# Filler matmuls on the tensor engine at the idle spots of four stages

A Trainium2 kernel in raw Bass, reviewed for correctness before it was run.

## The reference

~~~python
import math
import jax, jax.numpy as jnp
from jax import lax
import numpy as np
D_MODEL = 1024
BATCH = 1
SEQ = 512
DEPTH = 2
CTX_LEN = 256
GRID_W = 64
DEEPNORM_ALPHA = (2.0 * DEPTH) ** 0.25
DEEPNORM_BETA = (8.0 * DEPTH) ** -0.25
LN_EPS = 1e-6
SSD_HEAD_DIM = 64
D_SSD = D_MODEL
SSD_HEADS = D_SSD // SSD_HEAD_DIM
SSD_GROUPS = 4
SSD_HPG = SSD_HEADS // SSD_GROUPS
SSD_STATE = 128
SSD_CHUNK = 128
CONV_W = 5
CONV_CH = D_SSD + 2 * SSD_GROUPS * SSD_STATE
POOL_GROUPS = 4
POOL_CH = D_MODEL // 8
POOL_WINDOWS = (2, 4, 8, 16)
POOL_OUT = D_MODEL // POOL_GROUPS
PEER_HEADS = 8
N_KEYS = 128
N_EXPERTS = N_KEYS * N_KEYS
PEER_TOPK = 16
PEER_QDIM = 256
D_HALF = PEER_QDIM // 2
PEER_BLOCK = 128
COL_B = D_SSD
COL_C = COL_B + SSD_GROUPS * SSD_STATE
COL_DTF = COL_C + SSD_GROUPS * SSD_STATE
COL_DTB = COL_DTF + SSD_HEADS
SCAN_COLS = COL_DTB + SSD_HEADS
COL_Z = SCAN_COLS
COL_POOL = COL_Z + D_SSD
COL_GP = COL_POOL + POOL_GROUPS * POOL_CH
COL_GS = COL_GP + D_MODEL
W_IN_COLS = COL_GS + D_MODEL
kernel_name = "hybrid_pool_ssd_peer_diffusion_block"
def layer_norm(x, g, b):
    xf = x.astype(jnp.float32)
    mu = jnp.mean(xf, axis=-1, keepdims=True)
    var = jnp.mean(jnp.square(xf - mu), axis=-1, keepdims=True)
    return ((xf - mu) * lax.rsqrt(var + LN_EPS) * g + b).astype(x.dtype)
def depthwise_conv(u, w, b):
    out = lax.conv_general_dilated(
        u, w[:, None, :], window_strides=(1,),
        padding=[(CONV_W // 2, CONV_W // 2)],
        dimension_numbers=("NWC", "WIO", "NWC"),
        feature_group_count=u.shape[-1])
    return out + b
def box_mean(u, w):
    L = u.shape[1]
    lo_off = w // 2
    hi_off = w - 1 - lo_off
    uf = u.astype(jnp.float32)
    cs = jnp.concatenate([jnp.zeros_like(uf[:, :1]), jnp.cumsum(uf, axis=1)], axis=1)
    t = jnp.arange(L)
    lo = jnp.maximum(t - lo_off, 0)
    hi = jnp.minimum(t + hi_off, L - 1)
    cnt = (hi - lo + 1).astype(jnp.float32).reshape((1, L) + (1,) * (u.ndim - 2))
    return ((cs[:, hi + 1] - cs[:, lo]) / cnt).astype(u.dtype)
def pool_branch(u, pool_w, pool_scale, on_grid):
    b, L, _ = u.shape
    ug = u.reshape(b, L, POOL_GROUPS, POOL_CH)
    outs = []
    for gi, w in enumerate(POOL_WINDOWS):
        ui = ug[:, :, gi]
        if on_grid:
            rows = L // GRID_W
            grid = box_mean(ui.reshape(b, rows, GRID_W, POOL_CH), w)
            grid = jnp.swapaxes(box_mean(jnp.swapaxes(grid, 1, 2), w), 1, 2)
            pooled = grid.reshape(b, L, POOL_CH)
        else:
            pooled = box_mean(ui, w)
        outs.append(pooled - ui)
    mixed = jnp.stack(outs, axis=2)
    y = jnp.einsum("blgc,gco->blgo", mixed, pool_w).reshape(b, L, D_MODEL)
    return y * pool_scale
def ssd_prepare(proj_scan, conv_w, conv_b):
    b, L, _ = proj_scan.shape
    xbc = jax.nn.silu(depthwise_conv(proj_scan[..., :COL_DTF], conv_w, conv_b))
    xh = xbc[..., :D_SSD].reshape(b, L, SSD_GROUPS, SSD_HPG, SSD_HEAD_DIM)
    bm = xbc[..., COL_B:COL_C].reshape(b, L, SSD_GROUPS, SSD_STATE)
    cm = xbc[..., COL_C:COL_DTF].reshape(b, L, SSD_GROUPS, SSD_STATE)
    dt_f = proj_scan[..., COL_DTF:COL_DTB].reshape(b, L, SSD_GROUPS, SSD_HPG)
    dt_b = proj_scan[..., COL_DTB:SCAN_COLS].reshape(b, L, SSD_GROUPS, SSD_HPG)
    return xh, bm, cm, dt_f, dt_b
def ssd_scan(xh, bm, cm, dt_raw, a_log, dt_bias, h0, reverse, with_output):
    if reverse:
        xh, bm, cm, dt_raw = [jnp.flip(t, 1) for t in (xh, bm, cm, dt_raw)]
    b, L = xh.shape[:2]
    nc = L // SSD_CHUNK
    dt = jax.nn.softplus(dt_raw + dt_bias.reshape(SSD_GROUPS, SSD_HPG))
    a = -jnp.exp(a_log.reshape(SSD_GROUPS, SSD_HPG))
    chunk = lambda t: t.reshape((b, nc, SSD_CHUNK) + t.shape[2:])
    xc, bc, cc, dtc = chunk(xh), chunk(bm), chunk(cm), chunk(dt)
    a_cum = jnp.cumsum(dtc * a, axis=2)
    decay_to_end = jnp.exp(a_cum[:, :, -1:] - a_cum)
    states = jnp.einsum("bcsgn,bcsgrp->bcgrpn", bc, (decay_to_end * dtc)[..., None] * xc)
    chunk_decay = jnp.exp(a_cum[:, :, -1])
    def step(h, inp):
        s, d = inp
        return d[..., None, None] * h + s, h
    h_last, h_in = lax.scan(step, h0, (jnp.moveaxis(states, 1, 0), jnp.moveaxis(chunk_decay, 1, 0)))
    if not with_output:
        return None, h_last
    h_in = jnp.moveaxis(h_in, 0, 1)
    seg = a_cum[:, :, :, None] - a_cum[:, :, None, :]
    lower = (jnp.arange(SSD_CHUNK)[:, None] >= jnp.arange(SSD_CHUNK)[None, :])[None, None, :, :, None, None]
    decay = jnp.exp(jnp.where(lower, seg, -jnp.inf))
    cb = jnp.einsum("bclgn,bcsgn->bclsg", cc, bc)
    wgt = cb[..., None] * decay * dtc[:, :, None]
    y = jnp.einsum("bclsgr,bcsgrp->bclgrp", wgt, xc)
    y = y + jnp.einsum("bclgn,bcgrpn->bclgrp", cc, h_in) * jnp.exp(a_cum)[..., None]
    y = y.reshape(b, L, SSD_GROUPS, SSD_HPG, SSD_HEAD_DIM)
    if reverse:
        y = jnp.flip(y, 1)
    return y, h_last
def bidir_ssd(xh, bm, cm, dt_f, dt_b, a_log, dt_bias, h0_f, h0_b, with_output):
    y_f, h_f = ssd_scan(xh, bm, cm, dt_f, a_log[0], dt_bias[0], h0_f, False, with_output)
    y_b, h_b = ssd_scan(xh, bm, cm, dt_b, a_log[1], dt_bias[1], h0_b, True, with_output)
    y = y_f + y_b if with_output else None
    return y, h_f, h_b
def ssd_finish(y, xh, z, d_skip, norm_g, w_ssd_out):
    b, L = y.shape[:2]
    y = y + d_skip.reshape(SSD_GROUPS, SSD_HPG)[..., None] * xh
    yg = (y.reshape(b, L, D_SSD) * jax.nn.silu(z)).astype(jnp.float32)
    yg = yg.reshape(b, L, SSD_GROUPS, D_SSD // SSD_GROUPS)
    yg = yg * lax.rsqrt(jnp.mean(yg * yg, axis=-1, keepdims=True) + LN_EPS)
    y = (yg.reshape(b, L, D_SSD) * norm_g).astype(z.dtype)
    return y @ w_ssd_out
def mixer_out(proj, y_ssd, xh, d_skip, norm_g, w_ssd_out, pool_w, pool_scale, w_o, on_grid):
    y_pool = pool_branch(proj[..., COL_POOL:COL_GP], pool_w, pool_scale, on_grid)
    y_s = ssd_finish(y_ssd, xh, proj[..., COL_Z:COL_POOL], d_skip, norm_g, w_ssd_out)
    merged = (jax.nn.sigmoid(proj[..., COL_GP:COL_GS]) * y_pool
              + jax.nn.sigmoid(proj[..., COL_GS:W_IN_COLS]) * y_s)
    return merged @ w_o
def peer(h, w_q, sub_keys, u_tab, v_tab):
    b, L, _ = h.shape
    q = (h @ w_q).reshape(b, L, PEER_HEADS, 2, D_HALF)
    scores = jnp.einsum("blhtd,htkd->blhtk", q, sub_keys)
    sv, si = lax.top_k(scores, PEER_TOPK)
    n_cand = PEER_TOPK * PEER_TOPK
    cand_s = (sv[..., 0, :, None] + sv[..., 1, None, :]).reshape(b, L, PEER_HEADS, n_cand)
    cand_i = (si[..., 0, :, None] * N_KEYS + si[..., 1, None, :]).reshape(b, L, PEER_HEADS, n_cand)
    top_s, pos = lax.top_k(cand_s, PEER_TOPK)
    idx = jnp.take_along_axis(cand_i, pos, axis=-1)
    gate = jax.nn.softmax(top_s.astype(jnp.float32), axis=-1).astype(h.dtype)
    n_tok = b * L
    n_sel = PEER_HEADS * PEER_TOPK
    nb = n_tok // PEER_BLOCK
    xb = h.reshape(nb, PEER_BLOCK, D_MODEL)
    ib = idx.reshape(nb, PEER_BLOCK, n_sel)
    gb = gate.reshape(nb, PEER_BLOCK, n_sel)
    def experts(args):
        xt, it, gt = args
        act = jax.nn.gelu(jnp.einsum("tkd,td->tk", u_tab[it], xt))
        return jnp.einsum("tk,tkd->td", gt * act, v_tab[it])
    out = lax.map(experts, (xb, ib, gb))
    return out.reshape(b, L, D_MODEL)
def setup_inputs(seed: int = 0) -> dict:
    key = jax.random.key(seed)
    ks = jax.random.split(key, 24)
    D = D_MODEL
    nrm = lambda k, shape, s: jax.random.normal(k, shape, jnp.float32) * s
    x = nrm(ks[0], (BATCH, SEQ, D), 1.0)
    c = nrm(ks[1], (BATCH, D), 1.0)
    ctx = nrm(ks[2], (BATCH, CTX_LEN, D), 1.0)
    c_ctx = nrm(ks[3], (D,), 1.0)
    w_mod = nrm(ks[4], (DEPTH, D, 6 * D), 0.5 * D ** -0.5)
    b_mod = nrm(ks[5], (DEPTH, 6 * D), 0.01)
    w_in = nrm(ks[6], (DEPTH, D, W_IN_COLS), D ** -0.5)
    conv_w = nrm(ks[7], (DEPTH, CONV_W, CONV_CH), CONV_W ** -0.5)
    conv_b = nrm(ks[8], (DEPTH, CONV_CH), 0.01)
    a_log = jnp.log(jax.random.uniform(ks[9], (DEPTH, 2, SSD_HEADS), jnp.float32, 1.0, 16.0))
    dt0 = jnp.exp(jax.random.uniform(ks[10], (DEPTH, 2, SSD_HEADS), jnp.float32,
                                     math.log(1e-3), math.log(1e-1)))
    dt_bias = dt0 + jnp.log(-jnp.expm1(-dt0))
    d_skip = 1.0 + nrm(ks[11], (DEPTH, SSD_HEADS), 0.1)
    ssd_norm_g = 1.0 + nrm(ks[12], (DEPTH, D_SSD), 0.1)
    w_ssd_out = nrm(ks[13], (DEPTH, D_SSD, D), D_SSD ** -0.5)
    pool_w = nrm(ks[14], (DEPTH, POOL_GROUPS, POOL_CH, POOL_OUT), POOL_CH ** -0.5)
    pool_scale = 1.0 + nrm(ks[15], (DEPTH, D), 0.1)
    w_o = nrm(ks[16], (DEPTH, D, D), DEEPNORM_BETA * D ** -0.5)
    ln_g = 1.0 + nrm(ks[17], (DEPTH, 2, D), 0.1)
    ln_b = nrm(ks[18], (DEPTH, 2, D), 0.01)
    w_q = nrm(ks[19], (DEPTH, D, PEER_HEADS * PEER_QDIM), D ** -0.5)
    sub_keys = nrm(ks[20], (DEPTH, PEER_HEADS, 2, N_KEYS, D_HALF), D_HALF ** -0.5)
    u_tab = nrm(ks[21], (DEPTH, N_EXPERTS, D), D ** -0.5)
    v_tab = nrm(ks[22], (DEPTH, N_EXPERTS, D), DEEPNORM_BETA)
    return {"x": x, "c": c, "ctx": ctx, "c_ctx": c_ctx, "w_mod": w_mod, "b_mod": b_mod,
            "w_in": w_in, "conv_w": conv_w, "conv_b": conv_b, "a_log": a_log, "dt_bias": dt_bias,
            "d_skip": d_skip, "ssd_norm_g": ssd_norm_g, "w_ssd_out": w_ssd_out, "pool_w": pool_w,
            "pool_scale": pool_scale, "w_o": w_o, "ln_g": ln_g, "ln_b": ln_b, "w_q": w_q,
            "sub_keys": sub_keys, "u_tab": u_tab, "v_tab": v_tab}
def reference(x, c, ctx, c_ctx, w_mod, b_mod, w_in, conv_w, conv_b, a_log, dt_bias, d_skip,
              ssd_norm_g, w_ssd_out, pool_w, pool_scale, w_o, ln_g, ln_b, w_q, sub_keys, u_tab, v_tab):
    D = D_MODEL
    silu_c = jax.nn.silu(c)
    silu_cc = jax.nn.silu(c_ctx)
    for l in range(DEPTH):
        last = l == DEPTH - 1
        mod = (silu_c @ w_mod[l] + b_mod[l])[:, None, :]
        sh1, sc1, g1, sh2, sc2, g2 = jnp.split(mod, 6, axis=-1)
        n_ctx_cols = 2 * D if last else 6 * D
        mod_c = silu_cc @ w_mod[l][:, :n_ctx_cols] + b_mod[l][:n_ctx_cols]
        mods_c = jnp.split(mod_c, n_ctx_cols // D)
        hc = ctx * (1 + mods_c[1]) + mods_c[0]
        proj_c = hc @ (w_in[l][:, :SCAN_COLS] if last else w_in[l])
        xh_c, b_c, c_c, dtf_c, dtb_c = ssd_prepare(proj_c[..., :SCAN_COLS], conv_w[l], conv_b[l])
        h0 = jnp.zeros((ctx.shape[0], SSD_GROUPS, SSD_HPG, SSD_HEAD_DIM, SSD_STATE), ctx.dtype)
        y_c, hf_c, hb_c = bidir_ssd(xh_c, b_c, c_c, dtf_c, dtb_c, a_log[l], dt_bias[l], h0, h0, not last)
        h = x * (1 + sc1) + sh1
        proj = h @ w_in[l]
        xh, bm, cm, dtf, dtb = ssd_prepare(proj[..., :SCAN_COLS], conv_w[l], conv_b[l])
        y, _, _ = bidir_ssd(xh, bm, cm, dtf, dtb, a_log[l], dt_bias[l], hf_c, hb_c, True)
        mix = mixer_out(proj, y, xh, d_skip[l], ssd_norm_g[l], w_ssd_out[l], pool_w[l], pool_scale[l],
                        w_o[l], True)
        x = layer_norm(DEEPNORM_ALPHA * x + g1 * mix, ln_g[l, 0], ln_b[l, 0])
        h2 = x * (1 + sc2) + sh2
        x = layer_norm(DEEPNORM_ALPHA * x + g2 * peer(h2, w_q[l], sub_keys[l], u_tab[l], v_tab[l]),
                       ln_g[l, 1], ln_b[l, 1])
        if not last:
            mix_c = mixer_out(proj_c, y_c, xh_c, d_skip[l], ssd_norm_g[l], w_ssd_out[l], pool_w[l],
                              pool_scale[l], w_o[l], False)
            ctx = layer_norm(DEEPNORM_ALPHA * ctx + mods_c[2] * mix_c, ln_g[l, 0], ln_b[l, 0])
            h2c = ctx * (1 + mods_c[4]) + mods_c[3]
            ctx = layer_norm(DEEPNORM_ALPHA * ctx
                             + mods_c[5] * peer(h2c, w_q[l], sub_keys[l], u_tab[l], v_tab[l]),
                             ln_g[l, 1], ln_b[l, 1])
    return x
_drawn_inputs = setup_inputs
def setup_inputs(seed=0):
    import zlib
    import numpy as np
    out = dict(_drawn_inputs(seed))
    spreads = {}
    factors = {'ctx': 8.0,
     'c_ctx': 8.0,
     'b_mod': 4.752,
     'conv_b': 8.0,
     'd_skip': 90.797,
     'ssd_norm_g': 4.957,
     'pool_scale': 4.925}
    for name, (base, spread) in spreads.items():
        noise = np.random.default_rng([zlib.crc32(name.encode()), seed]).standard_normal(out[name].shape)
        drawn = base * np.exp(spread * noise) if base else spread * noise
        out[name] = __import__('jax').numpy.asarray(drawn.astype(out[name].dtype))
    for name, factor in factors.items():
        out[name] = (out[name] * factor).astype(out[name].dtype)
    return out
~~~

## The kernel before

This version passed the check below.

Parts that the change does not touch are left out, as marked.

~~~python
from contextlib import ExitStack
import numpy as np
import concourse.bass as bass
from concourse import mybir
F32 = mybir.dt.float32
U32 = mybir.dt.uint32
F32R = mybir.dt.float32r
ALU = mybir.AluOpType
ACT = mybir.ActivationFunctionType
AX_X = mybir.AxisListType.X
LATENT, CONTEXT = 0, 1
P = 128
D = 1024
KT = D // P
DEPTH = 2
SEQ, CTX_LEN, GRID_W = 512, 256, 64
ALPHA = (2.0 * DEPTH) ** 0.25
EPS = 1e-6
HEADS, HEAD_DIM, GROUPS = 16, 64, 4
HPG = HEADS // GROUPS
GW = HPG * HEAD_DIM
CONV_W = 5
SCAN_TILES = 16
X_TILES, B_TILES = 8, 4
POOL_WINDOWS = (2, 4, 8, 16)
PEER_HEADS, N_KEYS, TOPK = 8, 128, 16
N_EXPERTS = N_KEYS * N_KEYS
COL_DT, COL_Z = 2048, 2080
COL_POOL = COL_Z + D
BANK = 512
WIDE = 256
PC_CONV, PC_BIAS, PC_SCALE, PC_NORM, PC_N = 0, 80, 96, 104, 112
HR_ALOG, HR_BIAS, HR_SKIP, HR_N = 0, 32, 64, 80
W_SCAN, W_Z, W_POOL, W_GP, W_GS, W_SSD, W_O, W_Q, W_MOD = 0, 8, 12, 14, 18, 22, 26, 30, 38
N_MOD = 6 * D // WIDE
N_WIDE = W_MOD + N_MOD
WIDE_SLOTS = 3
HI_SLOTS = 2
YT = (6, 7, 0, 1)
HALVES = (slice(0, KT // 2), slice(KT // 2, KT))
SBUF_FREE = 16512
RING = 8
NJ = 2
QUAD = P // NJ
RANKS = 16 // NJ
PAD = 8
NEG = -3.0e38
A_HT, A_XTOK, A_BT, A_CT, A_BTOK, A_ZS, A_HIN, A_SCR, A_ROWS = 0, 4096, 8192, 10240, 12288, 14336, 18432, 24576, 32000
A_TMP = A_HIN + 4096
A_NORM = A_SCR + 2048
ARENA = A_ROWS + PC_N + HR_N + KT * 32 + 16 + 4 * 288 + 480 - 200
PRE_WORDS = {2: 7200 + 96, 4: 512 + 64 + 16 + 96 + 256}
PRE_BLOCKS = {2: 22, 4: 6}
class Bag:
    pass
class Signal:
    def __init__(self, k, name):
        self.sem = k.ctx.enter_context(k.nc.semaphore(name))
# ... lines 59 to 63 left out
def setup(nc, ctx, io):
# ... lines 65 to 98 left out
    k.ps = ctx.enter_context(nc.psum_tensor("banks", [P, 8, BANK], F32))
# ... lines 100 to 227 left out
    unit = unit or k.nc.gpsimd
    for n in range(k.next_cut, last + 1):
        for half, rows in enumerate(HALVES):
            engine.wait_ge(k.wide_rounded.sem, 2 * (n - k.cut0) + half + 1)
            unit.tensor_tensor(k.wide_lo[:, n % WIDE_SLOTS, rows], k.wide[:, n % WIDE_SLOTS, rows],
                               k.wide_hi[:, n % HI_SLOTS, rows].bitcast(F32), ALU.subtract) \
                .then_inc(k.wide_cut.sem, 1)
    k.next_cut = max(k.next_cut, last + 1)
def take_wide(k, pe, n):
    if n > k.taken:
        k.taken, k.second_half = n, 2 * (n - k.cut0) + 2
        pe.wait_ge(k.wide_cut.sem, k.second_half - 1)
    return k.wide_hi[:, n % HI_SLOTS], k.wide_lo[:, n % WIDE_SLOTS]
def signal_used(k, matmul):
    if k.used_up:
        matmul.then_inc(k.wide_used.sem, k.used_up)
        k.used_up = 0
def finish_used(k, pe):
    if k.used_up:
        pe.drain().then_inc(k.wide_used.sem, k.used_up)
        k.used_up = 0
def product(k, pe, out, lhs, rhs, ready=None):
    nc = k.nc
    for kt in range(KT):
        if ready:
            ready(kt)
        if kt == KT // 2 and k.second_half:
            pe.wait_ge(k.wide_cut.sem, k.second_half)
            k.second_half = 0
        (lh, ll), (rh, rl) = lhs(kt), rhs(kt)
        signal_used(k, nc.tensor.matmul(out, lh, rh, start=(kt == 0), stop=False))
        nc.tensor.matmul(out, lh, rl, start=False, stop=False)
        last = nc.tensor.matmul(out, ll, rh, start=False, stop=(kt == KT - 1))
    return last
def turn_tokens(k, pe, NT, tb):
    for kt in range(KT):
        if kt >= 2:
            pe.wait_ge(k.h_hi.sem, k.h_hi.at(kt - 1))
        for t in range(NT):
            last = k.nc.tensor.transpose(k.ps[:, kt % 2, t * P:(t + 1) * P],
                                         k.res[:, tb + t, kt * P:(kt + 1) * P], k.ident[:])
        last.then_inc(k.xt_ready.sem, 1)
def modulate(k, act, v, T):
# ... lines 271 to 284 left out
def stage_mods(k):
# ... lines 286 to 291 left out
    with nc.Block() as block:
        @block.sync
        def _(sp):
# ... lines 295 to 298 left out
            load_wides(k, sp, n_blk)
            for dst, src in ((k.ident[:], io["ident"]), (k.tri[:], io["tri"]), (k.iota[:], io["iota"]),
                             (k.fold[:], io["fold"])):
                sp.dma_start(dst, src).then_inc(k.loaded.sem, 16)
# ... lines 303 to 309 left out
        def _(act):
            act.wait_ge(k.cols_loaded.sem, 16)
            act.wait_ge(k.consts_set.sem, 1)
            nc.scalar.activation(k.csil[:, :, 0:2], cvec, ACT.Silu).then_inc(k.h_ready.sem, 1)
            for i in range(mods.count + 1):
                mods.take(act, i)
        @block.gpsimd
# ... lines 317 to 321 left out
        def _(pe):
            pe.wait_ge(k.h_ready.sem, 1)
            pe.wait_ge(k.bias_loaded.sem, 16)
            for i in range(mods.count + 1):
                mods.multiply(pe, i)
            finish_used(k, pe)
# ... lines 328 to 333 left out
def more_mods(k, layer, first, rows, parts, w0, rounds, per, alone=False):
# ... lines 335 to 337 left out
    parts = parts.rearrange("p (a c) -> p a c", a=2)
    span, count = per * WIDE, rounds * per
    bank = (lambda i: 7) if alone else (lambda i: 6 + i % 2)
    def load(sp, r):
        cut = slice(first * WIDE + r * span, first * WIDE + (r + 1) * span)
# ... lines 343 to 349 left out
    def multiply(pe, i):
        if i < count:
            n = w0 + i
            pe.wait_ge(k.wide_landed[n % WIDE_SLOTS].sem, 16 * (n // WIDE_SLOTS + 1))
            if i >= 2 and not alone:
                pe.wait_ge(k.mod_used.sem, used0 + i - 1)
            for kt in range(KT):
                q = kt % 4
                last = nc.tensor.matmul(k.ps[32 * q:32 * q + 32, bank(i), 0:WIDE], k.csil[:, kt],
                                        k.wide[:, n % WIDE_SLOTS, kt], start=(kt < 4), stop=(kt >= 4))
                signal_used(k, last)
# ... lines 361 to 364 left out
    def combine(pe, i):
# ... lines 366 to 369 left out
        pe.wait_ge(k.mod_moved.sem, moved0 + i + 1)
        out = k.ps[0:2, bank(i), WIDE:2 * WIDE]
        nc.tensor.matmul(out, k.pick[:], parts[:, i % 2], start=True, stop=False)
        nc.tensor.matmul(out, k.ones[0:1, 0:2], rows[0:1, (i % per) * WIDE:(i % per + 1) * WIDE], start=False, stop=True) \
# ... lines 374 to 378 left out
    def move(act, i):
        if i < count:
            act.wait_ge(k.mod_parts.sem, parts0 + i + 1)
            if i >= 2:
                act.wait_ge(k.mod_ready.sem, ready0 + i - 1)
            nc.scalar.copy(parts[:, i % 2], k.ps[:, bank(i), 0:WIDE]).then_inc(k.mod_moved.sem, 1)
    def copy_out(act, last):
        act.wait_ge(k.mod_ready.sem, ready0 + last + 1)
        nc.scalar.copy(rows[0:2, (last % per) * WIDE:(last % per + 1) * WIDE], k.ps[0:2, bank(last), WIDE:2 * WIDE]) \
            .then_inc(k.mod_used.sem, 1)
    def done(sp):
        sp.wait_ge(k.mod_kept.sem, kept0 + 16 * rounds)
    m = Bag()
    m.load, m.keep, m.multiply, m.take, m.done, m.count = load, keep, multiply, take, done, count
    m.combine, m.move, m.copy_out = combine, move, copy_out
    for x in (k.mod_ready, k.mod_used, k.mod_parts, k.mod_moved):
        x.advance(count)
    for x in (k.mod_bias, k.mod_kept):
        x.advance(16 * rounds)
    k.cut0, k.next_round, k.next_cut = k.cut0 + count, k.next_round + count, k.next_cut + count
    return m
def mixer_views(k):
# ... lines 401 to 417 left out
def stage_project(k, layer, stream, w0, full):
    nc, io = k.nc, k.io
    T = SEQ if stream == 0 else CTX_LEN
# ... lines 421 to 600 left out
    return w0 + n_wide
def decay_steps(k, v, NT, bank):
    nc = k.nc
    nt = slice(0, NT)
# ... lines 605 to 652 left out
def stage_states(k, layer, stream, w0=None, rows=True, mod_layer=0, first=0, count=0):
    nc, io = k.nc, k.io
    T = SEQ if stream == 0 else CTX_LEN
    NT = T // P
# ... lines 657 to 667 left out
    with nc.Block() as block:
# ... lines 669 to 710 left out
        def _(act):
            if rows:
                act.wait_ge(k.cum_turned.sem, k.cum_turned.at(1))
                nc.scalar.copy(cum_rows, k.ps[0:32, 0, 0:T].rearrange("p (t c) -> p t c", t=NT)).then_inc(k.cum_moved.sem, 1)
            for i in range(mods.count + 1 if mods else 0):
                mods.take(act, i)
        @block.tensor
        def _(pe):
            if rows:
                for t in range(NT):
                    last = nc.tensor.transpose(k.ps[0:32, 0, t * P:(t + 1) * P], v.cum[:, t, 0:32], k.ident[:])
                last.then_inc(k.cum_turned.sem, 1)
            for i in range(2 if mods else 0):
                mods.multiply(pe, i)
            for n, (d, t, o) in enumerate(steps):
# ... lines 726 to 732 left out
                last.then_inc(k.state_ready.sem, 1)
                for i in range(2 + each * n, 2 + each * (n + 1) if n < len(steps) - 1 else mods.count + 1) if mods else ():
                    mods.multiply(pe, i)
            if mods:
# ... lines 737 to 739 left out
    if rows:
        k.cum_turned.advance(1)
        k.cum_moved.advance(1)
        k.cum_kept.advance(16)
    return w0 + mods.count if mods else None
def stage_outputs(k, stream, squares_here, w0, mod_layer, first, count):
    nc, io = k.nc, k.io
    T = SEQ if stream == 0 else CTX_LEN
    NT = T // P
# ... lines 749 to 764 left out
    Y, INT, CB = (0, 2), 4, 6
    row0 = [x.base for x in k.sums_landed]
    gates = k.gates[:].rearrange("p a c -> p (a c)")
    mods = more_mods(k, mod_layer, first, gates[:, 4096 - count * WIDE:4096], k.arena[:, A_BTOK:A_BTOK + 512],
                     w0, 1, count, alone=True)
    turns = {4 * i: i for i in range(count)}
    turns[len(units) - 1] = count
    with nc.Block() as block:
        @block.gpsimd
# ... lines 774 to 784 left out
        def _(sp):
            mods.load(sp, 0)
            for n, (t, d, g) in enumerate(units):
# ... lines 788 to 792 left out
                sp.dma_start(cum_rows[:, n % 4].rearrange("p h c -> p (h c)"),
                             io["cum"][t, h0:h0 + HPG].rearrange("h c -> (h c)").unsqueeze(0).to_broadcast([P, HPG * P])) \
                    .then_inc(k.sums_landed[n % 4].sem, 16)
            load_wides(k, sp, w0 + count + WIDE_SLOTS)
            mods.keep(sp, 0)
            mods.done(sp)
        @block.tensor
        def _(pe):
# ... lines 801 to 821 left out
            for n, (t, d, g) in enumerate(units):
                if d == 1 and g == 0 and t + 1 < NT:
                    both(t + 1)
                if g == 3 - d and (t, d) in inters:
                    i = inters.index((t, d))
                    if i >= 1:
                        pe.wait_ge(k.inter_read.sem, k.inter_read.at(i))
                    o = order(d, t)
                    h_in = k.hfin[:, d] if o == 0 else v.hin[:, d, o - 1]
                    for gg in range(GROUPS):
                        last = nc.tensor.matmul(k.ps[:, INT + gg // 2, (gg % 2) * GW:(gg % 2 + 1) * GW],
                                                v.CT[:, gg, t * P:(t + 1) * P], h_in[:, gg * GW:(gg + 1) * GW],
                                                start=True, stop=True)
                    last.then_inc(k.inter_ready.sem, 1)
                if n in turns:
                    i = turns[n]
                    if i >= 1:
                        mods.combine(pe, i - 1)
                    mods.multiply(pe, i)
                    if i == count:
                        finish_used(k, pe)
                intra(n)
        @block.scalar
        def _(act):
            def squares(t):
                act.wait_ge(k.gated.sem, k.gated.at(t + 1))
                for g in range(GROUPS):
                    nc.scalar.activation(sq, v.zs[:, t, g * GW:(g + 1) * GW], ACT.Square,
                                         accum_out=ss[:, t, g:g + 1])
                    act.drain()
            for n, (t, d, g) in enumerate(units):
                if n in turns and turns[n] >= 1:
                    i = turns[n]
                    mods.move(act, i - 1)
                    if i >= 2:
                        mods.copy_out(act, i - 2)
                act.wait_ge(k.sums_landed[n % 4].sem, row0[n % 4] + 16 * (n // 4 + 1))
                if n >= 4:
                    tt, dd, gg = units[n - 4]
                    if (dd, gg) == (1, GROUPS - 1):
                        act.wait_ge(k.y_ready.sem, k.y_ready.at(tt + 1))
                    else:
                        act.wait_ge(k.group_summed.sem, k.group_summed.at(n - 3 - tt))
                for h in range(HPG):
# ... lines 866 to 870 left out
                nc.scalar.activation(m_buf[:, n % 4], m_buf[:, n % 4], ACT.Exp, scale=-1.0) \
                    .then_inc(k.decay_ready.sem, 1)
                if squares_here and (d, g) == (1, GROUPS - 1) and t >= 1:
                    squares(t - 1)
            mods.copy_out(act, count - 1)
            if squares_here:
                squares(NT - 1)
        @block.vector
        def _(dve):
# ... lines 880 to 893 left out
            def add_inter(t, d):
                if (t, d) in inters:
                    i = inters.index((t, d))
                    dve.wait_ge(k.inter_ready.sem, k.inter_ready.at(i + 1))
                    dve.drain()
                    nc.vector.tensor_tensor(heads(ytmp), heads(k.ps[:, INT:INT + 2].rearrange("p a b -> p (a b)")),
                                            bc(v.eac[:, t, d * 16:d * 16 + 16], [P, HEADS, HEAD_DIM]), ALU.mult) \
                        .then_inc(k.inter_read.sem, 1)
# ... lines 902 to 941 left out
    for x in (k.inter_ready, k.inter_read):
        x.advance(len(inters))
    return w0 + count
def norm_sums(k, dve, row, stats):
    nc = k.nc
# ... lines 947 to 971 left out
def stage_merge(k, layer, stream, w0):
    nc, io = k.nc, k.io
    T = SEQ if stream == 0 else CTX_LEN
    NT, tb = T // P, (2 if stream == 0 else 0)
    grid = stream == 0
    ROWS, COLS = (SEQ // GRID_W, GRID_W) if grid else (1, CTX_LEN)
# ... lines 978 to 989 left out
    SW = COLS + 2 * PAD
# ... lines 991 to 1254 left out
def stage_reload(k, layer):
    nc, io = k.nc, k.io
    NT, ROWS, COLS = SEQ // P, SEQ // GRID_W, GRID_W
# ... lines 1258 to 1261 left out
    SW = COLS + 2 * PAD
# ... lines 1263 to 1272 left out
    X, B, C, Z = (k.reloaded[i].base for i in range(4))
    with nc.Block() as block:
# ... lines 1275 to 1297 left out
        def _(pe):
            def mix(m):
                pe.wait_ge(k.mixed_ready.sem, k.mixed_ready.at(m // 2 + 1))
                if m >= 2:
                    pe.wait_ge(k.part_ready.sem, k.part_ready.at(m - 1))
                nc.tensor.matmul(k.ps[:, 4 + m % 2], pool_w[:, m // 2, (m % 2) * P:(m % 2 + 1) * P],
                                 mixed[:, m // 2], start=True, stop=True).then_inc(k.yp_proj.sem, 1)
            for m in range(X_TILES + B_TILES):
                if m == 0:
                    pe.wait_ge(k.reloaded[0].sem, X + 16 * X_TILES)
                if m == X_TILES:
                    pe.wait_ge(k.reloaded[1].sem, B + 16 * B_TILES)
                src = tiles[:, m] if m < X_TILES else v.BT[:, m - X_TILES]
                if m >= 4:
                    pe.wait_ge(k.turn_copied.sem, k.turn_copied.at(m - 3))
                for t in range(NT):
                    last = nc.tensor.transpose(k.ps[:, m % 4, t * P:(t + 1) * P], src[:, t * P:(t + 1) * P], k.ident[:])
                last.then_inc(k.turned.sem, 1)
            for g in range(4):
                if g == 0:
                    decay.sums(pe)
                mix(2 * g)
                mix(2 * g + 1)
        @block.scalar
        def _(act):
            decay.logs(act)
            for m in range(X_TILES + B_TILES):
                act.wait_ge(k.turned.sem, k.turned.at(m + 1))
                dst = (v.xtok[:, :, m * P:(m + 1) * P] if m < X_TILES
                       else v.Btok[:, :, (m - X_TILES) * P:(m - X_TILES + 1) * P])
                nc.scalar.copy(dst, k.ps[:, m % 4].rearrange("p (t c) -> p t c", c=P)).then_inc(k.turn_copied.sem, 1)
            decay.decays(act)
        @block.vector
        def _(dve):
            nc.vector.memset(pa, 0.0)
            nc.vector.memset(ra, 0.0)
            def join(m):
                if m == 0:
                    dve.wait_ge(k.reloaded[3].sem, Z + 128)
                dve.wait_ge(k.yp_proj.sem, k.yp_proj.at(m + 1))
                if m >= 2:
                    dve.wait_ge(k.part_kept[m % 2].sem, k.part_kept[m % 2].at(16 * (m // 2)))
                nc.vector.scalar_tensor_tensor(part[:, m % 2], k.ps[:, 4 + m % 2], v.pcols[:, PC_SCALE + m:PC_SCALE + m + 1],
                                               sig[:, m], ALU.mult, ALU.mult).then_inc(k.part_ready.sem, 1)
            decay.biased(dve)
# ... lines 1343 to 1364 left out
def box_means(k, dve, plane, win, ROWS, COLS, across, down, icnt, tmp):
# ... lines 1366 to 1370 left out
    dve.drain()
    def widen(bufs, count, axis_cut):
        src, w, step = bufs[0], 2, 0
        while True:
            extra = (win - w) // 2
            lo, n = PAD - extra, count + 2 * extra
            left, right = (1, 0) if w == 2 else (w // 4, w // 4)
            dst = bufs[1 + step % 2]
# ... lines 1379 to 1391 left out
def stage_finish(k, layer, w0):
# ... lines 1393 to 1406 left out
    yT = lambda kt, cut=slice(0, T): (k.act_a[:, kt, cut], k.act_b[:, kt, cut])
    mT = lambda kt, cut: (k.act_c[:, kt, cut], k.act_e[:, kt, cut])
    cols = lambda w, m: (lambda kt: tuple(part[:, kt, (m % 2) * P:(m % 2 + 1) * P] for part in w))
    n_wide = 8
    mods = io["mods"][layer, LATENT]
    P0, G0 = k.reloaded[0].base, k.reloaded[1].base
    with nc.Block() as block:
        @block.sync
        def _(sp):
            for m in range(8):
                sp.dma_start(merged[:, m], io["pre_part"][m]).then_inc(k.reloaded[0].sem, 16)
            for m in range(8):
                sp.dma_start(sgs[:, m], io["pre_gs"][m]).then_inc(k.reloaded[1].sem, 16)
            for dst, src in ((g1row, mods[2 * D:3 * D]), (lng, io["ln_g"][layer, 0]), (lnb, io["ln_b"][layer, 0])):
                sp.dma_start(dst, src.unsqueeze(0).to_broadcast([P, D])).then_inc(k.loaded.sem, 16)
            sp.dma_start(k.nextmod[:], mods[3 * D:5 * D].rearrange("(a t p) -> p a t", a=2, p=P),
                         allow_slow_non_contiguous=True).then_inc(k.cols_loaded.sem, 16)
            load_wides(k, sp, w0 + n_wide + WIDE_SLOTS)
            sp.wait_ge(k.loaded.sem, ld + 48)
        @block.tensor
        def _(pe):
            for kt in range(KT):
                if kt >= 4:
                    pe.wait_ge(k.yt_copied.sem, k.yt_copied.at(kt - 3))
                for t in range(NT):
                    if kt == 0:
                        pe.wait_ge(k.yn_ready.sem, k.yn_ready.at(t + 1))
                    last = nc.tensor.transpose(k.ps[:, YT[kt % 4], t * P:(t + 1) * P],
                                               v.zs[:, t, kt * P:(kt + 1) * P], k.ident[:])
                last.then_inc(k.yt_turned.sem, 1)
            for m in range(8):
                w = take_wide(k, pe, w0 + m // 2)
                if m >= 2:
                    pe.wait_ge(k.merged1.sem, k.merged1.at(m - 1))
                product(k, pe, k.ps[:, 2 + m % 2, 0:T], cols(w, m), yT,
                        ready=(lambda kt: pe.wait_ge(k.yt_copied.sem, k.yt_copied.at(kt + 1))) if m == 0 else None) \
                    .then_inc(k.ys_proj.sem, 1)
                if m % 2 == 1:
                    k.used_up += 1
                if m == 7:
                    finish_used(k, pe)
            for n, (quarter, t) in enumerate(output_order(NT)):
                w = take_wide(k, pe, w0 + 4 + quarter)
# ... lines 1450 to 1574 left out
def chooser(k, layer, v):
# ... lines 1576 to 1665 left out
    def masks_of(pool, u):
        pool.wait_ge(k.gate_copied.sem, b0["gate_copied"] + u + 1)
        if u >= 1:
            pool.wait_ge(k.lhs_ready.sem, b0["lhs_ready"] + RANKS * u)
        shape = [P, TOPK, QUAD]
        nc.gpsimd.tensor_tensor(masks, k.fold[:].unsqueeze(1).to_broadcast(shape),
# ... lines 1672 to 1687 left out
def stage_peer(k, layer, stream, w0, last_stage, ahead=False):
    nc, io = k.nc, k.io
    T = SEQ if stream == 0 else CTX_LEN
# ... lines 1691 to 1697 left out
    UNITS = NT * PEER_HEADS
    SEL = UNITS * TOPK
    GROUPS_N = SEL // NJ
    M = 2 * PEER_HEADS
    N_BLOCKS = PEER_HEADS + (PRE_BLOCKS[NT] if ahead else 0)
# ... lines 1703 to 1705 left out
    AN = AT // P
# ... lines 1707 to 1709 left out
    HEAD = 4
    passes = ([(m, 0, 1) for m in range(HEAD)] + [(m, 0, NT) for m in (HEAD, HEAD + 1)]
              + [(m, 1, NT) for m in range(HEAD)] + [(m, 0, NT) for m in range(HEAD + 2, M)])
    N = len(passes)
    need = lambda u: 2 * u + 2 if u < 2 else max(i for i, x in enumerate(passes) if x[0] // 2 == u % PEER_HEADS) + 1
    FIRST, REST, STEP = 6.0, 8.0, 2.0 * NT
    PROJ = max(REST + STEP, FIRST + 11.0) + 0.5
# ... lines 1717 to 1719 left out
    ROW = 2.6
    dot_at = lambda g: FIRST + 22.0 + ROW * g
    PRE, ITEM = proj_at(N) + 8.0, (8.0 if short else 13.0)
# ... lines 1723 to 1725 left out
    PRE_SCAN = X_TILES + B_TILES if short else SCAN_TILES
    Z_ITEMS, FIRST_Z = 8, 1 + PRE_SCAN
    ITEMS = FIRST_Z if short else FIRST_Z + Z_ITEMS + 20
# ... lines 1729 to 1735 left out
    if back:
        b = back_views(v)
        decay = decay_steps(k, b, AN, 6)
        BACK = dot_at(((NT - 1) * PEER_HEADS + 2) * TOPK) + 4.0
        BACK_M = X_TILES + B_TILES
        back_at, round_at = (lambda m: BACK + 8.0 * m), (lambda r: BACK + 8.0 * BACK_M + 10.0 * r)
        rounds = [(d, g) for d in range(2) for g in range(GROUPS)]
    with nc.Block() as block:
# ... lines 1744 to 1826 left out
        def _(dve):
# ... lines 1828 to 1901 left out
            def retrieve():
# ... lines 1903 to 1916 left out
                for u in range(UNITS):
                    t = u // PEER_HEADS
                    for n in range(TOPK):
# ... lines 1920 to 1940 left out
                        if n == 9 and u + 2 < UNITS:
                            c.best_pairs(dve, u + 2)
                        if n == 12 and u + 2 < UNITS:
                            c.weigh(dve, u + 2)
                    if u % PEER_HEADS == 1 and t >= 1:
# ... lines 1946 to 1949 left out
        def _(act):
# ... lines 1951 to 1978 left out
            def project():
# ... lines 1980 to 1994 left out
                for e in range(ITEMS):
                    yield item_at(e + 1) + 0.5
                    act.wait_ge(k.pre["proj"].sem, pre0["proj"] + e + 1)
                    bank = k.ps[:, 5 + e % 2, 0:AT]
                    z = e - FIRST_Z
                    if z >= 0 and e >= FIRST_Z + 1:
                        act.wait_ge(k.pre_kept[keep_of(e)].sem, kept0[keep_of(e)] + 16 * kept_before(e))
                    if e == 0:
                        nc.scalar.copy(v.stage[:, 0, 0:AN * 32], bank[:, 0:AN * 32]).then_inc(k.pre["out"].sem, 1)
                        act.drain().then_inc(k.pre["evac"].sem, 1)
                    elif z < 0:
# ... lines 2006 to 2008 left out
                        if m >= 2:
                            act.wait_ge(k.pre["conv"].sem, pre0["conv"] + m - 1)
                        nc.scalar.copy(v.upad[:, m % 2, 2:2 + AT], bank).then_inc(k.pre["evac"].sem, 1)
                        yield item_at(e + 1) + 8.0
                        smooth(m)
                    else:
                        kind = ACT.Silu if z < Z_ITEMS else ACT.Copy if z < Z_ITEMS + 4 else ACT.Sigmoid
                        nc.scalar.activation(v.stage[:, e % 2], bank, kind).then_inc(k.pre["out"].sem, 1)
                        act.drain().then_inc(k.pre["evac"].sem, 1)
            def states():
# ... lines 2019 to 2033 left out
            def copies(t):
                for j in range(NJ):
                    for half in range(2):
# ... lines 2037 to 2039 left out
                        if t >= 1:
                            act.wait_ge(k.dots.sem, b0["dots"] + t * PEER_HEADS * RANKS)
                        nc.scalar.copy(k.copies[:, j, half * BANK:(half + 1) * BANK],
                                       k.ps[:, 4 + (n % 2 if t and two_banks else 0)]).then_inc(k.copy_ready.sem, 1)
            def retrieve():
# ... lines 2045 to 2050 left out
                c.softmax(act, 1)
                for u in range(UNITS):
                    t = u // PEER_HEADS
                    for q in range(RANKS):
                        g = u * RANKS + q
                        yield dot_at(2 * g + 1) + 1.4
                        act.wait_ge(k.dots.sem, b0["dots"] + g + 1)
# ... lines 2058 to 2067 left out
                        last.then_inc(k.lhs_ready.sem, 1)
                        if q == 2 and u + 1 < UNITS:
                            c.take_gates(act, u + 1)
                        if q == 5 and u + 2 < UNITS:
                            c.softmax(act, u + 2)
                    if u % PEER_HEADS == PEER_HEADS - 1 and t + 1 < NT:
                        yield from copies(t + 1)
                    if u % PEER_HEADS == 1 and t >= 1:
                        norm_root(k, act, c.stats, late + t - 1)
                norm_root(k, act, c.stats, late + NT - 1)
            weave(queries(), retrieve(), *([project()] if ahead else []), *([states()] if back else []))
        @block.tensor
        def _(pe):
            def queries():
                def score(i):
                    m, lo, hi = passes[i]
                    pe.wait_ge(k.q_copied.sem, nth(k.q_copied, i + 1))
                    if i >= 2:
                        pe.wait_ge(k.s_copied.sem, nth(k.s_copied, i - 1))
                    for t in range(lo, hi):
                        last = nc.tensor.matmul(k.ps[:, 5 + i % 2, t * P:(t + 1) * P],
                                                v.qT[:, i % 2, t * P:(t + 1) * P], v.keys[:, m], start=True, stop=True)
                    last.then_inc(k.s_proj.sem, 1)
                yield 0.0
                for kt in range(KT):
                    last = nc.tensor.transpose(k.ps[:, 2 + kt // 4, kt % 4 * P:(kt % 4 + 1) * P],
                                               k.res[:, tb, kt * P:(kt + 1) * P], k.ident[:])
                    if kt % 4 == 3:
                        last.then_inc(k.xt_ready.sem, 1)
                for i, (m, lo, hi) in enumerate(passes):
                    between = i > HEAD and score_at(i - 1) < proj_at(i)
                    if between:
                        yield score_at(i - 1)
                        score(i - 1)
                    yield proj_at(i)
                    n = w0 + m // 2
                    cut = slice(lo * P, hi * P)
                    if m % 2 == 0 and lo == 0:
                        pe.wait_ge(k.wide_landed[n % WIDE_SLOTS].sem, 16 * (n // WIDE_SLOTS + 1))
                    if i == 0:
                        pe.wait_ge(k.h_ready.sem, nth(k.h_ready, KT))
                    if i == HEAD:
                        pe.wait_ge(k.h_ready.sem, nth(k.h_ready, 2 * KT))
                    if i >= 2:
                        pe.wait_ge(k.q_copied.sem, nth(k.q_copied, i - 1))
                    for kt in range(KT):
                        if i >= HEAD and kt and kt % 2 == 0:
                            yield proj_at(i) + lasts(i) / KT * kt
                        if kt == 4 and i > HEAD and not between:
                            yield score_at(i - 1)
                            score(i - 1)
# ... lines 2119 to 2135 left out
                    if i == HEAD - 1:
                        for kt in range(KT):
# ... lines 2138 to 2142 left out
                            for t in range(1, NT):
                                last = nc.tensor.transpose(k.ps[:, kt % 2, (t - 1) * P:t * P],
                                                           k.res[:, tb + t, kt * P:(kt + 1) * P], k.ident[:])
                            last.then_inc(k.xt_ready.sem, 1)
                finish_used(k, pe)
                yield score_at(N - 1)
                score(N - 1)
            def project():
                yield PRE
                pe.wait_ge(k.s_copied.sem, nth(k.s_copied, N))
                for kt in range(KT):
# ... lines 2154 to 2156 left out
                    for t in range(AN):
                        last = nc.tensor.transpose(k.ps[:, 5 + kt % 2, t * P:(t + 1) * P],
                                                   k.res[:, ab + t, kt * P:(kt + 1) * P], k.ident[:])
                    last.then_inc(k.pre["turn"].sem, 1)
                yield item_at(0)
# ... lines 2162 to 2199 left out
            def states():
                yield BACK
                pe.wait_ge(k.copy_ready.sem, k.copy_ready.at(2 * NJ * NT))
                for m in range(BACK_M):
# ... lines 2204 to 2207 left out
                    for t in range(AN):
                        last = nc.tensor.transpose(k.ps[:, 4 + m % 2, t * P:(t + 1) * P], v.acc[:, m % 2, t * P:(t + 1) * P],
                                                   k.ident[:])
                    last.then_inc(k.turned.sem, 1)
                    if m == 1:
# ... lines 2213 to 2224 left out
            def copies(t):
# ... lines 2226 to 2229 left out
                for j in range(NJ):
                    for half in range(2):
# ... lines 2232 to 2237 left out
                        for quarter in range(4):
                            tokens = slice(t * P + j * QUAD, t * P + (j + 1) * QUAD)
                            for q in range(NJ):
                                last = nc.tensor.matmul(
                                    k.ps[q * QUAD:(q + 1) * QUAD, 4 + (n % 2 if t and two_banks else 0), quarter * P:(quarter + 1) * P],
                                    v.h2T[:, half * 4 + quarter, tokens], k.ident[:], start=True, stop=True)
                        last.then_inc(k.copy_proj.sem, 1)
            def retrieve():
                yield FIRST + 11.0
                c.spread(pe, 0)
                yield from copies(0)
                for u in range(UNITS):
                    t = u // PEER_HEADS
                    a = 2 * (t % 2)
                    first, final = u % PEER_HEADS == 0, u % PEER_HEADS == PEER_HEADS - 1
                    if first and t == 1:
                        pe.wait_ge(k.q_copied.sem, nth(k.q_copied, N))
                    if first and t >= 2:
                        pe.wait_ge(k.acc_read.sem, k.acc_read.at(t - 1))
                    for q in range(RANKS):
                        g = u * RANKS + q
                        yield dot_at(2 * g + 1) + 2.4
                        pe.wait_ge(k.lhs_ready.sem, b0["lhs_ready"] + g + 1)
                        for half in range(2):
                            for j in range(NJ):
                                mm = nc.tensor.matmul(
                                    k.ps[j * QUAD:(j + 1) * QUAD, a + half], v.lhs[:, g % 4, j],
                                    v.ring[:, (g * NJ + j) % RING, D + half * BANK:D + (half + 1) * BANK],
                                    start=(first and q == 0), stop=(final and q == RANKS - 1), skip_group_check=True)
                        mm.then_inc(k.slot_free.sem, 1)
                        if q == 0 and u + 1 < UNITS:
                            c.spread(pe, u + 1)
                    if final:
                        pe.drain().then_inc(k.acc_ready.sem, 1)
                        if t + 1 < NT:
                            yield from copies(t + 1)
            weave(queries(), retrieve(), *([project()] if ahead else []), *([states()] if back else []))
    k.loaded.advance(64)
    if ahead:
        k.dt_parts.advance(1)
        k.dt_moved.advance(1)
        k.cols_loaded.advance(48)
        k.consts_set.advance(1)
        for i in range(4):
            k.pre_kept[i].advance(16 * sum(1 for e in range(ITEMS) if keep_of(e) == i))
        for name, count in (("turn", KT), ("h", KT), ("proj", ITEMS), ("evac", ITEMS), ("pad", 1), ("conv", PRE_SCAN),
                            ("out", ITEMS)):
            k.pre[name].advance(count)
    if back:
        k.back_in.advance(32)
        for x in k.back_landed:
            x.advance(8 * BACK_M)
# ... lines 2290 to 2299 left out
    for name in ("top_ready", "soft_done", "picked", "matched", "chosen", "spread", "idx_ready", "gate_copied",
                 "masks_ready"):
        k.sig[name].advance(UNITS)
    for x in (k.dots, k.lhs_ready, k.slot_free):
        x.advance(GROUPS_N)
# ... lines 2305 to 2313 left out
def build(nc, io):
    with ExitStack() as ctx:
# ... lines 2316 to 2325 left out
        w = stage_project(k, 0, CONTEXT, w, True)
        w = stage_states(k, 0, CONTEXT, w, mod_layer=0, first=8, count=12)
        w = stage_outputs(k, CONTEXT, False, w, 0, 20, 4)
        w = stage_merge(k, 0, CONTEXT, w)
        w = stage_peer(k, 0, CONTEXT, w, False, ahead=True)
        stage_reload(k, 0)
        w = stage_states(k, 0, LATENT, w, mod_layer=1, first=0, count=8)
        w = stage_outputs(k, LATENT, True, w, 1, 8, 8)
        w = stage_finish(k, 0, w)
# ... lines 2335 to 2347 left out
def kernel(x, c, ctx, c_ctx, w_mod, b_mod, w_in, conv_w, conv_b, a_log, dt_bias, d_skip,
# ... lines 2349 to 2351 left out
    A = np.asarray
# ... lines 2353 to 2365 left out
    arrays = {
# ... lines 2367 to 2376 left out
        "experts": np.concatenate([A(u_tab), A(v_tab)], axis=2).reshape(DEPTH * N_EXPERTS, 2 * D),
        "ident": np.eye(P, dtype=np.float32),
        "tri": np.stack([tri, tri.T], axis=1),
        "pick": np.tile(np.eye(32, 2, dtype=np.float32), (4, 1)),
        "fold": np.tile(np.eye(QUAD, dtype=np.float32), (NJ, 1)),
        "iota": np.tile(np.arange(TOPK, dtype=np.float32), (P, 1)),
# ... lines 2383 to 2387 left out
    for name, a in arrays.items():
        arrays[name] = np.ascontiguousarray(a)
        io[name] = nc.dram_tensor(f"in_{name}", a.shape, F32, kind="ExternalInput").ap()
    io["mods"] = nc.dram_tensor("mod_rows", (DEPTH, 2, 6 * D), F32, kind="Internal").ap()
    for name, tiles in (("pre_scan", SCAN_TILES), ("pre_z", 8), ("pre_pool", 4), ("pre_gp", 8), ("pre_gs", 8), ("pre_part", 8)):
        io[name] = nc.dram_tensor(name, (tiles, P, SEQ), F32, kind="Internal").ap()
    io["cum"] = nc.dram_tensor("cum_rows", (4, 32, P), F32, kind="Internal").ap()
    io["pre_dt"] = nc.dram_tensor("pre_dt", (P, P), F32, kind="Internal").ap()
    io["out"] = nc.dram_tensor("out_x", (SEQ, D), F32, kind="ExternalOutput").ap()
# ... lines 2397 to 2400 left out
~~~

## The change

The tensor engine's clock falls to half rate when the engine idles, so stages that start or end with a wait run their next matmuls slowly. The change adds `keep_busy`, which multiplies the identity by itself into a PSUM bank whose contents nobody needs. It calls it at the start and end of the output stage, at the end of the reload stage, at the start of the finish stage, and in the query and final retrieval phases of the expert stage. The results are thrown away, so values and semaphore counts should not change.

~~~diff
--- before.py
+++ after.py
@@ -245,8 +245,11 @@
 def finish_used(k, pe):
     if k.used_up:
         pe.drain().then_inc(k.wide_used.sem, k.used_up)
         k.used_up = 0
+def keep_busy(k, bank, count):
+    for _ in range(count):
+        k.nc.tensor.matmul(k.ps[:, bank, 0:P], k.ident[:], k.ident[:], start=True, stop=True)
 def product(k, pe, out, lhs, rhs, ready=None):
     nc = k.nc
     for kt in range(KT):
         if ready:
@@ -839,9 +842,13 @@
                         mods.combine(pe, i - 1)
                     mods.multiply(pe, i)
                     if i == count:
                         finish_used(k, pe)
+                if n == 0:
+                    keep_busy(k, INT + 1, 28)
                 intra(n)
+            if squares_here:
+                keep_busy(k, 7, 20)
         @block.scalar
         def _(act):
             def squares(t):
                 act.wait_ge(k.gated.sem, k.gated.at(t + 1))
@@ -1317,8 +1324,9 @@
                 if g == 0:
                     decay.sums(pe)
                 mix(2 * g)
                 mix(2 * g + 1)
+            keep_busy(k, 7, 8)
         @block.scalar
         def _(act):
             decay.logs(act)
             for m in range(X_TILES + B_TILES):
@@ -1424,8 +1432,9 @@
             load_wides(k, sp, w0 + n_wide + WIDE_SLOTS)
             sp.wait_ge(k.loaded.sem, ld + 48)
         @block.tensor
         def _(pe):
+            keep_busy(k, 7, 16)
             for kt in range(KT):
                 if kt >= 4:
                     pe.wait_ge(k.yt_copied.sem, k.yt_copied.at(kt - 3))
                 for t in range(NT):
@@ -2093,8 +2102,9 @@
                     last = nc.tensor.transpose(k.ps[:, 2 + kt // 4, kt % 4 * P:(kt % 4 + 1) * P],
                                                k.res[:, tb, kt * P:(kt + 1) * P], k.ident[:])
                     if kt % 4 == 3:
                         last.then_inc(k.xt_ready.sem, 1)
+                keep_busy(k, 6, 8)
                 for i, (m, lo, hi) in enumerate(passes):
                     between = i > HEAD and score_at(i - 1) < proj_at(i)
                     if between:
                         yield score_at(i - 1)
@@ -2264,8 +2274,10 @@
                                     k.ps[j * QUAD:(j + 1) * QUAD, a + half], v.lhs[:, g % 4, j],
                                     v.ring[:, (g * NJ + j) % RING, D + half * BANK:D + (half + 1) * BANK],
                                     start=(first and q == 0), stop=(final and q == RANKS - 1), skip_group_check=True)
                         mm.then_inc(k.slot_free.sem, 1)
+                        if u == UNITS - 1 and RANKS // 2 <= q < RANKS - 1:
+                            keep_busy(k, 6, 5)
                         if q == 0 and u + 1 < UNITS:
                             c.spread(pe, u + 1)
                     if final:
                         pe.drain().then_inc(k.acc_ready.sem, 1)
~~~

## The check

The check is the build for the chip, then a run in the instruction-level simulator with its race detector on. The run must end, and the outputs must be finite and agree with the reference within bounds. The ways it can end:

A. it passes
B. a data race: two accesses to the same memory (SBUF, PSUM or DRAM) that nothing orders, a PSUM bank conflict among them
C. a semaphore race: a wait that different increments can meet, or an increment or clear that is not ordered with a wait and can change what the wait sees
D. deadlock or hang: instructions wait on each other for ever, whether the build finds the cycle, the simulator stops, or the run times out
E. NaN or inf turns up in an output or on the way
F. wrong values: finite, but they differ from the reference by more than the check allows
G. a read of memory that was never written or still holds another tile's data, or an access out of bounds
H. the build refuses the kernel: no space, an operand or instruction that the hardware rules do not allow, or a check of the builder such as low-precision accumulation
I. the chip stops the program with an error

## The review, before the run

`keep_busy` writes `k.ps[:, bank, 0:P]` on all 128 partitions, with `start=True, stop=True`, no wait and no increment. Semaphore totals are therefore unchanged. The operands are `k.ident` twice. It is loaded in the first stage and already serves as a matmul operand in `copies`. Back-to-back PE writes to one bank complete in order. What remains is whether another engine uses the chosen bank at that moment, and whether an accumulation group is open in it.

**Output stage, start: bank 5 (`INT + 1`).** At n = 0 no inter product has been issued, because the first needs `g == 3 - d`, so n = 3 at the earliest. That product is a later PE write with `start=True`, and DVE reads only after `inter_ready`. Safe.

**Output stage, end: bank 7, only under `squares_here`.** This bank belongs to `more_mods(..., alone=True)`, where `bank = (lambda i: 7)`.
- For the latent call count = 8 and there are 32 units, so `turns[31] = 8`. At n = 31 PE runs `combine(7)`, which writes `k.ps[0:2, 7, 256:512]` and raises `mod_ready`. It then runs `intra(31)` and the 20 new matmuls.
- ACT reads that result in `mods.copy_out(act, count - 1)`, after its whole unit loop and after `squares(NT - 2)`. It waits for `mod_ready`, which orders it after `combine` only.
- Nothing makes PE wait for this copy. `copy_out` raises `mod_used`, but the fillers wait for nothing. The preceding `intra(31)` depends, through DVE, on the Exp of unit 31, which ACT issues before `squares` and `copy_out`.
- The bytes are disjoint: columns 0:128 written, columns 256:512 read on partitions 0:2. The bank and the first quadrant are the same. The Trainium skill's PSUM page says a TensorE write and a ScalarE read in one bank and quadrant collide even at disjoint columns.
- The visible old code is careful at bank level. In two-bank mode `multiply` waits for `mod_used` before writing columns 0:256, although `copy_out` reads 256:512. In alone mode `move(i - 1)` precedes `copy_out(i - 2)`, so that read falls after the next multiply has finished. The fillers are the first PE write to bank 7 after the last `combine`, and they break that order.

**Reload stage, end: bank 7.** Transposes use banks 0–3 and `mix` uses 4–5. The bank given to `decay_steps` is not shown here; the expert stage passes 6. With 6 this is safe. With 7 the fillers would write into the bank given to `decay_steps`. The next stage touches bank 7 first from PE.

**Finish stage, start: bank 7.** `YT` has 7 as its second bank, so the next access is a PE transpose. ACT reads after `yt_turned`. The last stage's reads are behind the block's end. Safe.

**Expert stage, start: bank 6.** Its first use in this stage is `score(1)`, later on PE. `project`, `states` and `retrieve` start later. Safe.

**Expert stage, last unit, q = 4, 5, 6: bank 6.** `project` alternates banks 5 and 6.
- In the context run ITEMS = 45. The last item, 44, is in bank 5; item 43 is the last in bank 6.
- ACT evacuates item 43 at `item_at(44) + 0.5`. ACT handles q = 4 of unit 15 at `dot_at(249) + 1.4`, about 676.8.
- With 13 per item this holds if `item_at(0)` is below about 104. PRE is probably near 82 plus the turning time, so the margin is small but likely there. If so, ACT program order followed by `lhs_ready` orders the evacuation before the fillers.
- `states` ends roughly 50 earlier than the fillers in the latent run. Its readers precede the `dots` and `lhs_ready` chain.

Numerics are untouched: no live column is overwritten at the places traced. No wait is added, so no new deadlock.

The place that deserves the least trust is `keep_busy(k, 7, 20)` against the last `copy_out`. It passes only if the detector compares bytes and not banks.

A 0.30, B 0.61, C 0.01, D 0.01, E 0.01, F 0.03, G 0.01, H 0.02, I 0.00

Forecast: B

## The result

The version failed with a data race.

~~~text
PsumBankConflict: PSUM bank conflict (core 0): PE WRITE(banks) and the earlier Activation READ(banks) both use PSUM bank 7, partitions 0-31, and nothing orders them: the earlier instruction is Activation instruction #1084 and engine PE is only synchronized with Activation instructions through #1079. Two engines may not access one 2048-byte PSUM bank within the same 32-partition quadrant at the same time, reads included and whether or not their bytes overlap (here partitions 0-1 on Activation and 0-127 on PE): the bank is one single-ported RAM per partition and the hardware does not arbitrate. On trn2 the NEFF runs to completion and NRT reports TRAINIUM_NC_ERROR_TYPE_PSUM_COLLISION (NRT_EXEC_COMPLETED_WITH_ERR, code 1004), a colliding read can return corrupted data and a colliding Activation or DVE write is mostly dropped; measured for every pairing of a PE write, an Activation read or write and a DVE read or write in one block, clean across quadrants and across banks. Order the two with a semaphore wait, or put them on different banks. (neuron-cc's scheduler fences such pairs, in a pass concourse does not run; Tile serializes the accesses to each PSUM bank.)
Prior Instruction I-11098 : ACT TensorCopy wait:S[mod_ready]>=40 out=[dt.float32@pooled_gates_54_set+3840:[[4096, 2], [1, 256]]] in=[dt.float32@banks_set+3840:[[4096, 2], [1, 256]]]  update:S[mod_used]++1
Current Instruction I-10760 :  PE Matmult out=[dt.float32@banks_set+3584:[[4096, 128], [1, 128]]] in=[dt.float32@identity_56_set:[[128, 128], [1, 128]], dt.float32@identity_56_set:[[128, 128], [1, 128]]] start_tensor_calc=True stop_tensor_calc=True tile_size=(128, 128) tile_position=(0, 0) 
~~~

## The repair

A later version passed the same check. Against the failing version:

~~~diff
--- before.py
+++ after.py
@@ -841,19 +841,19 @@
                     if i >= 1:
                         mods.combine(pe, i - 1)
                     mods.multiply(pe, i)
                     if i == count:
                         finish_used(k, pe)
                 if n == 0:
                     keep_busy(k, INT + 1, 28)
                 intra(n)
             if squares_here:
-                keep_busy(k, 7, 20)
+                keep_busy(k, CB, 20)
         @block.scalar
         def _(act):
             def squares(t):
                 act.wait_ge(k.gated.sem, k.gated.at(t + 1))
                 for g in range(GROUPS):
                     nc.scalar.activation(sq, v.zs[:, t, g * GW:(g + 1) * GW], ACT.Square,
                                          accum_out=ss[:, t, g:g + 1])
                     act.drain()
             for n, (t, d, g) in enumerate(units):
@@ -1427,19 +1427,19 @@
                 sp.dma_start(sgs[:, m], io["pre_gs"][m]).then_inc(k.reloaded[1].sem, 16)
             for dst, src in ((g1row, mods[2 * D:3 * D]), (lng, io["ln_g"][layer, 0]), (lnb, io["ln_b"][layer, 0])):
                 sp.dma_start(dst, src.unsqueeze(0).to_broadcast([P, D])).then_inc(k.loaded.sem, 16)
             sp.dma_start(k.nextmod[:], mods[3 * D:5 * D].rearrange("(a t p) -> p a t", a=2, p=P),
                          allow_slow_non_contiguous=True).then_inc(k.cols_loaded.sem, 16)
             load_wides(k, sp, w0 + n_wide + WIDE_SLOTS)
             sp.wait_ge(k.loaded.sem, ld + 48)
         @block.tensor
         def _(pe):
-            keep_busy(k, 7, 16)
+            keep_busy(k, 6, 16)
             for kt in range(KT):
                 if kt >= 4:
                     pe.wait_ge(k.yt_copied.sem, k.yt_copied.at(kt - 3))
                 for t in range(NT):
                     if kt == 0:
                         pe.wait_ge(k.yn_ready.sem, k.yn_ready.at(t + 1))
                     last = nc.tensor.transpose(k.ps[:, YT[kt % 4], t * P:(t + 1) * P],
                                                v.zs[:, t, kt * P:(kt + 1) * P], k.ident[:])
                 last.then_inc(k.yt_turned.sem, 1)
~~~

## Which parts matter

Each of these was run through the same check:

- only the part of the repair at lines 850 to 850 (from `keep_busy(k, 7, 20)`) of the failing version: passed the check
- only the part of the repair at lines 1436 to 1436 (from `keep_busy(k, 7, 16)`) of the failing version: failed with a data race, as before

## Why

**The fault.** The line is `keep_busy(k, 7, 20)` at the end of the PE block in `stage_outputs`, guarded by `if squares_here:`. Each filler writes `k.ps[:, 7, 0:P]` and waits for nothing.

Bank 7 is still in use there. The stage builds its modulation work with `alone=True`, so `bank = (lambda i: 7)`. At the last unit PE runs `mods.combine(pe, count - 1)`, which writes `k.ps[0:2, 7, 256:512]` and raises `mod_ready`. PE then runs `intra(n)` and goes straight to the fillers.

ACT reads the combined row only after its whole unit loop, in `mods.copy_out(act, count - 1)`. That copy waits for `mod_ready`, so it comes after `combine`. It raises `mod_used`, but PE does not wait for that before the fillers.

**The message fits by arithmetic.**
- The read starts at word 3840 = 7 · 512 + 256, on 2 partitions and 256 columns. This is `k.ps[0:2, bank(last), WIDE:2 * WIDE]` with bank 7.
- The write starts at word 3584 = 7 · 512, on 128 partitions and 128 columns, with the identity as both operands. This is a filler in bank 7.
- The copy's destination, offset 3840 in the gates, is 4096 − 8 · 256 + 7 · 256, the last of the latent call's eight blocks of 256 columns. The context call's last block lands on the same offset, but `squares_here` is False there.
- `mod_ready>=40` fits the latent call if the first stage counts 8: 8 + 12 + 4 + 8 + 8 = 40. That first count is inferred from `first=8` in the next call.
- PE is synchronised with ACT through #1079, and the copy is #1084. Between the last unit's Exp and the copy, ACT issues the four Square activations of `squares(t - 1)`. If drains and waits are not numbered, the Exp is #1079 and the copy #1084. The numbering rule is not shown.

The bytes do not overlap: columns 0:128 against 256:512. The conflict is over the bank and partitions 0–31.

**The repair.** Changing that call to `keep_busy(k, CB, 20)` moves the fillers to bank 6. Alone, this part passed. It is a cure: PE no longer touches bank 7 between the last `combine` and the end of the block, so the late copy has the bank to itself. The pass also shows that bank 6's readers are ordered before the fillers, though the lines that do it are left out.

The other part, `keep_busy(k, 7, 16)` to bank 6 in `stage_finish`, has nothing to do with the failure. Alone, it left the data race as before, and without it the version passed. Those fillers run in a new block, after the copy's block has ended.

All other `keep_busy` calls are unchanged in the passing version.

Making PE wait on `mod_used` for the last copy before the fillers would also order the two, at the price of a wait where the code wants PE busy (not run).

**Not settled.** The left-out lines of `combine` and `intra` hide how the old code kept each earlier `copy_out` apart from the next PE write to bank 7.

## On a chip

Yes, it could do harm whenever the two accesses overlap in time. The PSUM page of the Trainium skill reports that a TensorE write meeting a ScalarE read in one bank and quadrant raises a collision even at disjoint columns, that the run ends with status 1004, and that the read can return wrong data. Here that data would be the last modulation columns; how often the overlap would occur on a chip is not shown.

## The review in hindsight

The review named the cause and chose the right letter. The deciding step was to look for a wait on PE behind the last copy: "Nothing makes PE wait for this copy. `copy_out` raises `mod_used`, but the fillers wait for nothing." It then did not let disjoint columns close the matter, and compared by bank and quadrant instead.

Its chance of 0.30 for a pass rested on "It passes only if the detector compares bytes and not banks." That was more doubt than needed, because the check itself counts a PSUM bank conflict as a data race.

Two suspicions were left open: the reload fillers in bank 7, and the timing margin of the last unit's fillers in bank 6. The later passing version keeps both calls unchanged. The finish-stage call was judged safe, and the runs of the parts agree.

## What to carry to other kernels

A filler instruction whose result is discarded is still a write to its PSUM bank. For each one, find the last access by another engine to that bank and quadrant, and the wait that puts the filler after it. An engine's last read of a buffer at the end of a block may have no waiter, because nothing used to follow it; added work there needs a bank with no open reader or writer, or a wait, and in either case check that no accumulation group is open in that bank. Disjoint columns in one bank do not make two engines safe.
